# Six-step network of feed-forward blocks and two attention and scan mixers

A Trainium2 kernel in Tile, and a series of changes to it. Each change is traced through the code, then its result is given.

`run` keeps 256 tokens as two 128-row tiles `x` and applies the six entries of `STEPS`, four `ffn` blocks and two mixers. `Stream.load` brings weights in by DMA on the sync queue, and the scalar and vector engines split each into a rounded part `hi` and a remainder `lo`, so that a weight product becomes three partial products. `mixer1` combines windowed attention (`scores`, `window`, `attention`) with a gated scan over four 64-token chunks whose output gathers in the two PSUM tiles `bo`, and `proj` adds the result to `x`. SBUF tiles share slots by tag (`a4`, `b1`, `b2`, `b4`) and PSUM tiles by `ps`, `pa` and `pb`. Tile derives the data dependencies and semaphores, while `order` and `in_turn` add edges of class `NoSync` that only fix issue order.

## The inputs

The reference program's inputs, by name, type and shape:

~~~text
x: float32 [1, 256, 1024]
positions: int32 [1, 256]
pre_norm: float32 [2, 1024]
pre_w_gate: float32 [2, 1024, 2816]
pre_w_up: float32 [2, 1024, 2816]
pre_w_down: float32 [2, 2816, 1024]
mix_norm: float32 [2, 1024]
post_norm: float32 [2, 1024]
post_w_gate: float32 [2, 1024, 2816]
post_w_up: float32 [2, 1024, 2816]
post_w_down: float32 [2, 2816, 1024]
e_w_in: float32 [1, 1024, 3760]
e_conv_w: float32 [1, 4, 2048]
e_conv_b: float32 [1, 2048]
e_dt_bias: float32 [1, 16]
e_a_log: float32 [1, 16]
e_d_skip: float32 [1, 16]
e_ssm_norm: float32 [1, 1024]
e_q_a_norm: float32 [1, 384]
e_w_q_b: float32 [1, 384, 768]
e_kv_a_norm: float32 [1, 256]
e_w_kv_b: float32 [1, 256, 1024]
e_q_norm: float32 [1, 96]
e_k_norm: float32 [1, 96]
e_w_out: float32 [1, 1536, 1024]
o_w_in: float32 [1, 1024, 2320]
o_q_norm: float32 [1, 64]
o_k_norm: float32 [1, 64]
o_sinks: float32 [1, 8]
o_w_gate_b: float32 [1, 16, 256]
o_gate_bias: float32 [1, 256]
o_gla_norm: float32 [1, 128]
o_w_out: float32 [1, 1024, 1024]
~~~

## The kernel

This version passes the check below. Parts that the changes do not touch are left out, as marked.

~~~python
import numpy as np
import concourse.bass as bass
import concourse.tile as tile
from concourse import mybir
dt = mybir.dt
F32 = dt.float32
F32R = dt.float32r
BF16 = dt.bfloat16
I32 = dt.int32
AF = mybir.ActivationFunctionType
ALU = mybir.AluOpType
X = mybir.AxisListType.X
P = 128
S = 256
D = 1024
KT = D // P
FF = 2816
NF = FF // P
G0 = 4
LAG = 6
TURN = 8
EPS = 1e-6
BIG = 1e30
TWO_PI = 2.0 * np.pi
# ... lines 25 to 27 left out
def by_roots(c):
    r = np.roots(c[::-1])
    root, = (float(x.real) for x in r if x.imag == 0)
    pairs = [(1.0, -float(x.real), float(x.imag) ** 2) for x in r if x.imag > 0]
    m = np.sqrt(abs(c[-1]))
    pairs[0] = tuple(float(f * y) for f, y in zip((m, m, m * m), pairs[0]))
    assert c[-1] < 0 and len(pairs) == 4
    return root, pairs
ROOT, PAIRS = by_roots(LOG1P)
ROW = {}
# ... lines 38 to 42 left out
ROW_N = _c
SQ = {n: slice(i * P, (i + 1) * P) for i, n in enumerate(("ident", "u", "u64"))}
def two_pi_parts():
    parts, rest = [], TWO_PI
    for _ in range(3):
        m, e = np.frexp(rest)
        p = float(np.ldexp(np.floor(m * 4096), e - 12))
        parts.append(p)
        rest -= p
    return parts + [rest]
class Stream:
    def __init__(self, nc, pool, flat, raw_bufs, bufs):
        self.nc, self.pool, self.flat = nc, pool, flat
        self.raw_bufs, self.bufs = raw_bufs, bufs
        self.off = 0
        self.n = 0
    def load(self, widths):
        nc = self.nc
        res = []
        for i, x in enumerate(widths):
            raw = self.pool.tile([P, x], F32, tag="raw", name=f"raw{self.n}_{i}", bufs=self.raw_bufs)
            nc.sync.dma_start(out=raw, in_=self.flat[self.off:self.off + P * x].rearrange("(p w) -> p w", w=x))
            self.off += P * x
            hi = self.pool.tile([P, x], F32R, tag="wh", name=f"wh{self.n}_{i}", bufs=self.bufs)
            lo = self.pool.tile([P, x], F32R, tag="wl", name=f"wl{self.n}_{i}", bufs=self.bufs)
            self.cast = nc.scalar.copy(out=hi, in_=raw)
            if i == 0:
                self.first = self.cast
            nc.vector.tensor_tensor(out=lo, in0=raw, in1=hi.bitcast(F32), op=ALU.subtract)
            res.append((hi, lo))
        self.n += 1
        return res
class Net:
    def __init__(self, tc, edge, big, sb, wp, ps, args):
        self.tc, self.nc = tc, tc.nc
        self.edge, self.big, self.sb, self.ps, self.args = edge, big, sb, ps, args
        self.st = Stream(self.nc, wp, args["w"], 4, 8)
        self.k = 0
    def uid(self):
        self.k += 1
        return self.k
    def blk(self, shape, name, dtype=F32, grp="b"):
        size = int(np.prod(shape[1:])) * 4
        tag, bufs = next((t, n) for t, m, n in self.POOLS[grp] if size <= m)
        return self.big.tile(shape, dtype, tag=tag, name=f"{name}_{self.uid()}", bufs=bufs)
    def small(self, shape, name, dtype=F32, bufs=1):
        return self.sb.tile(shape, dtype, tag="s_" + name, name=f"{name}_{self.uid()}", bufs=bufs)
    def bank(self, shape, name):
        return self.ps.tile(shape, F32, tag="ps", name=f"p_{name}_{self.uid()}", bufs=4)
    def sbank(self, shape, name, grp="b"):
        return self.ps.tile(shape, F32, tag="p" + grp, name=f"m_{name}_{self.uid()}", bufs=2)
    tbank = sbank
    def transpose(self, out, in_):
        k = in_.shape[0]
        return self.nc.tensor.transpose(out, in_, self.ident[:k, :k])
    def order(self, later, earlier):
        self.tc.add_manual_dep(later.ins, earlier.ins.name,
                               mybir.DependencyInfo(mybir.DependencyClass.NoSync, mybir.DependencyReason.DATA), reason="order")
    def in_turn(self, run):
        for a, b in zip(run, run[1:]):
            self.order(b, a)
    POOLS = {"a": (("a4", 4096, 9),), "b": (("b1", 1024, 2), ("b2", 2048, 4), ("b4", 4096, 13))}
    def constants(self):
        nc, a = self.nc, self.args
        self.sq = self.sb.tile([P, 3 * P], F32, tag="sq", name="sq", bufs=1)
        nc.gpsimd.dma_start(out=self.sq, in_=a["sq"])
        self.ident = self.sq[:, SQ["ident"]]
        self.mhalf = self.small([P, 8], "mhalf")
        nc.gpsimd.memset(self.mhalf, -0.5)
        self.roots = self.small([P, 4], "roots")
        for i, (_, shift, _) in enumerate(PAIRS):
            nc.gpsimd.memset(self.roots[:, i:i + 1], shift)
    def constants_more(self):
        nc, a = self.nc, self.args
        self.row = self.sb.tile([P, ROW_N], F32, tag="row", name="row", bufs=1)
# ... lines 118 to 132 left out
        self.identb = self.edge.tile([P, P], BF16, tag="identb", name="identb", bufs=1)
# ... lines 134 to 190 left out
    def gain(self, i, queue=None):
        g = self.blk([P, D], f"gain{i}")
        (queue or self.nc.gpsimd).dma_start(out=g, in_=self.args["gains"][i].partition_broadcast(P))
        return g
    def split(self, hi, lo, src):
        self.nc.scalar.copy(out=hi, in_=src)
        self.nc.vector.tensor_tensor(out=lo, in0=src, in1=hi.bitcast(F32), op=ALU.subtract)
    def power(self, out, in_):
        self.pow = self.nc.gpsimd.tensor_tensor(out=out, in0=in_, in1=self.mhalf[:, :in_.shape[1]], op=ALU.pow)
    def new_hT(self):
        return [self.blk([P, 2, 2, S], f"hT{j}", F32R) for j in range(4)]
    @staticmethod
    def hk(hT, k):
        return hT[k // 2][:, k % 2, 0, :], hT[k // 2][:, k % 2, 1, :]
    def norm(self, x, t, g, hT):
# ... lines 206 to 226 left out
        return turned
    def mm_tok(self, out, at, ks, t, w, first, last):
        mm = self.nc.tensor.matmul
        c = slice(t * P, (t + 1) * P)
        for i, k in enumerate(ks):
            ah, al = at(k)
            ah, al = ah[:, c], al[:, c]
            wh, wl = w[i]
            mm(out, ah, wh, start=first and i == 0, stop=False)
            mm(out, al, wh, start=False, stop=False)
            mm(out, ah, wl, start=False, stop=last and i == len(ks) - 1)
    def in_tok(self, out, hT, t, w, n, per):
        for s, (hi, lo) in enumerate(w):
            ww = [(hi[:, j * n:(j + 1) * n], lo[:, j * n:(j + 1) * n]) for j in range(per)]
            self.mm_tok(out, lambda k: self.hk(hT, k), range(per * s, per * s + per), t, ww, s == 0, s == len(w) - 1)
    def in_ch(self, out, hT, w):
        mm = self.nc.tensor.matmul
        hi, lo = w
        for k in range(KT):
            cs = slice(k * P, (k + 1) * P)
            xh, xl = self.hk(hT, k)
            mm(out, hi[:, cs], xh, start=k == 0, stop=False)
            mm(out, hi[:, cs], xl, start=False, stop=False)
            mm(out, lo[:, cs], xh, start=False, stop=k == KT - 1)
    def in_ch2(self, out, hT, w, within=None):
        mm = self.nc.tensor.matmul
        hi, lo = w
        for k in range(KT):
            cs = slice(k * P, (k + 1) * P)
            first = mm(out, hi[:, cs], hT[k // 2][:, k % 2], start=k == 0, stop=k == KT - 1, skip_group_check=True)
            run = [first] + within() if k == 0 and within else []
            second = mm(out[:, 0, :], lo[:, cs], self.hk(hT, k)[0], start=False, stop=k == KT - 1, skip_group_check=True)
            if run:
                self.in_turn(run + [second])
    def proj(self, nk, at, x, scale, after, turn=TURN, lag=LAG):
        nc, st = self.nc, self.st
        after(None, 0)
        acc = [[self.bank([P, 512], "acc") for _ in range(2)] for _ in range(2)]
        def step(k, w, t, halves=(0, 1)):
            ah, al = at(k, t)
            for h in halves:
                s = slice(h * 512, (h + 1) * 512)
                o = acc[t][h]
                first = nc.tensor.matmul(o, ah, w[0][:, s], start=k == 0, stop=False)
                nc.tensor.matmul(o, al, w[0][:, s], start=False, stop=False)
                nc.tensor.matmul(o, ah, w[1][:, s], start=False, stop=k == nk - 1)
                if t and turned and 2 * (k - nk + lag) + h >= turn:
                    self.order(first, turned.pop(0))
        def finish(t, h):
            s = slice(h * 512, (h + 1) * 512)
            nc.vector.scalar_tensor_tensor(out=x[t][:, s], in0=acc[t][h], scalar=scale, in1=x[t][:, s],
                                           op0=ALU.mult, op1=ALU.add)
            return after(t, h) or []
        turned = []
        held, k = [], 0
        while k < nk:
            for w in st.load([D] * min(2, nk - k)):
                step(k, w, 0)
                if k < nk - lag:
                    step(k, w, 1)
                else:
                    held.append((k, w))
                k += 1
        for h in range(2):
# ... lines 291 to 296 left out
    def ffn(self, hT, x, after):
        nc, st = self.nc, self.st
        act = [[self.blk([P, 4, S], f"act{s}{i}", F32R, grp="ab"[s == "l" and i > 1]) for i in range(6)] for s in "hl"]
        n0 = G0 * P
        wg = [s for _ in range(2) for s in st.load([2 * n0, 2 * n0])]
        wu = [s for _ in range(2) for s in st.load([2 * n0, 2 * n0])]
        for t in range(2):
# ... lines 304 to 309 left out
            def turn(t=t, sg=sg):
                tp = self.tbank([P, G0, P], "ffT", "a")
                run = [self.transpose(tp[:, j, :], sg[:, j * P:(j + 1) * P]) for j in range(G0)]
                c = (slice(None), slice(0, G0), slice(t * P, (t + 1) * P))
                self.split(act[0][0][c], act[1][0][c], tp)
                return run
            if t == 0:
                turn()
        for f in range(G0, NF):
            w = st.load([D, D])
            v = self.blk([P, 2, S], "sg")
            for j in range(2):
                b = self.bank([P, 2, S], "gu"[j])
                self.in_ch2(b, hT, w[j], turn if (f, j) == (G0 + 1, 0) else None)
                nc.scalar.copy(out=v[:, j, :], in_=b[:, 1, :])
                nc.vector.tensor_tensor(out=v[:, j, :], in0=v[:, j, :], in1=b[:, 0, :], op=ALU.add)
            sg = v[:, 0, :]
# ... lines 327 to 329 left out
        def at(k, t):
            c = slice(t * P, (t + 1) * P)
            return act[0][k // 4][:, k % 4, c], act[1][k // 4][:, k % 4, c]
        self.proj(NF, at, x, 0.5, after)
    def log1p_exp(self, v, e, name, behind=None):
        nc = self.nc
        first = nc.scalar.activation(out=e, in_=v, func=AF.Abs)
        if behind is not None:
            self.order(first, behind)
        nc.scalar.activation(out=e, in_=e, func=AF.Exp, scale=-1.0)
        acc = self.blk(list(v.shape), name)
        nc.vector.tensor_scalar(out=acc, in0=e, scalar1=LOG1P[-1], scalar2=None, op0=ALU.mult)
        for c in LOG1P[-2::-1]:
            nc.vector.scalar_tensor_tensor(out=acc, in0=acc, scalar=c, in1=e, op0=ALU.add, op1=ALU.mult)
        return acc
    def neg_log1p_exp(self, v, e, name):
        nc = self.nc
        nc.scalar.activation(out=e, in_=v, func=AF.Abs)
        nc.scalar.activation(out=e, in_=e, func=AF.Exp, scale=-1.0)
        acc, sq_ = self.blk(list(v.shape), name), self.blk([P, 2] + list(v.shape[1:]), name + "q")
        sq = [sq_[:, i] for i in range(2)]
        nc.vector.scalar_tensor_tensor(out=acc, in0=e, scalar=-ROOT, in1=e, op0=ALU.add, op1=ALU.mult)
        for i, (scale, _, add) in enumerate(PAIRS):
            q = sq[i % 2]
            nc.scalar.activation(out=q, in_=e, func=AF.Square, scale=scale, bias=self.roots[:, i:i + 1])
            nc.vector.scalar_tensor_tensor(out=acc, in0=q, scalar=add, in1=acc, op0=ALU.add, op1=ALU.mult)
        return acc
    def attend(self, t, pt, v, out):
        nc = self.nc
        o = self.sbank([P, 4, P], "att_o", "a")
        for j in range(4):
            for b in range(t + 1):
                for e in range(2):
                    h = 2 * j + e
                    nc.tensor.matmul(o[64 * e:64 * e + 64, j, :], v(b, h), pt(b, h), start=b == 0, stop=b == t, skip_group_check=True)
        self.split(out[0], out[1], o)
    def normalize(self, p, den, eng=None):
        n, k = p.shape[1:]
        rden = self.small([P, n], f"rden{n}", bufs=2)
        self.nc.vector.reciprocal(out=rden, in_=den)
        (eng or self.nc.gpsimd).tensor_tensor(out=p, in0=p, in1=rden.unsqueeze(2).broadcast_to([P, n, k]), op=ALU.mult)
    def turn_probs(self, p, n, name, behind=None):
        nc = self.nc
        pt = self.blk([P, 8, P], name, grp="a")
        for j in range(2):
            tp = self.tbank([P, 4, P], "pT", "a")
            for i in range(4):
                first = self.transpose(tp[:, i, :], p(4 * j + i))
                if i == 0 and behind is not None:
                    self.order(first, behind)
            if (n + j) % 2:
                nc.vector.tensor_copy(out=pt[:, 4 * j:4 * j + 4, :], in_=tp)
            else:
                self.put = nc.scalar.copy(out=pt[:, 4 * j:4 * j + 4, :], in_=tp)
        return pt
    def conv_silu(self, c, b, out):
        nc = self.nc
        cw = self.conv[:, c, :]
        v = self.small([P, S], "cv", bufs=3)
        nc.scalar.activation(out=v, in_=b, func=AF.Identity, scale=cw[:, 3:4], bias=cw[:, 4:5])
        for s in (1, 2, 3):
            nc.vector.scalar_tensor_tensor(out=v[:, s:], in0=b[:, :S - s], scalar=cw[:, 3 - s:4 - s], in1=v[:, s:],
                                           op0=ALU.mult, op1=ALU.add)
        th = self.small([P, S], "cth", bufs=2)
        self.tanh = nc.scalar.activation(out=th, in_=v, func=AF.Tanh)
        return nc.vector.scalar_tensor_tensor(out=out, in0=th, scalar=1.0, in1=v, op0=ALU.add, op1=ALU.mult)
    def apply_rope(self, out, x, t, which, nh):
        nc = self.nc
        cg, sg = self.rope[which]
        tmp = self.small([P, nh, 2, 16], f"rtmp{nh}")
        for h in range(2):
            shape = [P, nh, 16]
            nc.gpsimd.tensor_tensor(out=out[:, :, h, :], in0=x[:, :, h, :], in1=cg[:, t, h:h + 1, :].broadcast_to(shape), op=ALU.mult)
            nc.gpsimd.tensor_tensor(out=tmp[:, :, h, :], in0=x[:, :, 1 - h, :], in1=sg[:, t, h:h + 1, :].broadcast_to(shape), op=ALU.mult)
        return nc.gpsimd.tensor_tensor(out=out, in0=out, in1=tmp, op=ALU.add)
    def mixer0(self, hT, x, after):
        nc, st, row = self.nc, self.st, self.row
        mm = nc.tensor.matmul
        u = self.sq[:, SQ["u"]]
        w1 = [s for _ in range(2) for s in st.load([800, 800])]
        w2 = [s for _ in range(2) for s in st.load([576, 576])]
# ... lines 411 to 416 left out
        for t in range(2):
# ... lines 418 to 422 left out
            junk = self.small([P, 512], "junk")
            nc.scalar.activation(out=junk[:, :384], in_=pq[:, 16:], func=AF.Square, scale=384.0 ** -0.5, accum_out=ssn[:, t, 0:1])
            nc.scalar.activation(out=junk[:, :256], in_=pk[:, :256], func=AF.Square, scale=1.0 / 16, accum_out=ssn[:, t, 1:2])
            nc.scalar.copy(out=pe[:, t, :], in_=pk[:, 256:])
            squares = nc.scalar.activation(out=junk[:, :32], in_=pk[:, 256:], func=AF.Square, accum_out=ssn[:, t, 2:3])
            nc.vector.tensor_scalar(out=ssn[:, t, 0:2], in0=ssn[:, t, 0:2], scalar1=EPS, scalar2=None, op0=ALU.add)
            self.power(rsn[:, t, :], ssn[:, t, 0:2])
# ... lines 430 to 440 left out
        BC = [self.blk([P, 4, S], n) for n in ("BT", "CT")]
        def xbc(c, out):
            w = st.load([D])[0]
            b = self.bank([P, S], "xbc")
            self.in_ch(b, hT, w)
            return self.conv_silu(c, b, out)
        for i in range(4):
            xbc(8 + i, BC[0][:, i, :])
        wq = st.load([768, 768])
        self.order(st.first, squares)
        wq += st.load([768])
        V = self.blk([P, 2, 8, 64], "V", grp="a")
        qT = [self.blk([96, 8, P], f"qT{t}", grp="a") for t in range(2)]
        kT = [self.blk([96, 8, P], f"kT{t}", grp="a") for t in range(2)]
        sq = self.small([P, 2, 8], "sqs")
        for t in range(2):
            qn = self.blk([P, 8, 96], "qnat", grp="a")
# ... lines 458 to 513 left out
        dts = self.edge.tile([P, 2, 16], F32, tag="dts", name="dts", bufs=1)
# ... lines 515 to 536 left out
        PT = {}
# ... lines 538 to 570 left out
        def decays(t):
# ... lines 572 to 577 left out
            E = [self.blk([P, 8, P], f"E{t}{j}") for j in range(2)]
# ... lines 579 to 596 left out
        def hv(a):
            return a.rearrange("p (h d) -> p h d", d=64)
# ... lines 599 to 613 left out
        def scan(t, E):
            for j in range(2):
                s = slice(512 * j, 512 * j + 512)
                b = self.sbank([P, 8, 64], "yd")
                for i in range(8):
                    h = 8 * j + i
                    mm(b[:, i, :], E[j][:, i, :], xd[t][:, 64 * h:64 * h + 64], start=True, stop=True)
                nc.vector.tensor_tensor(out=xs[t][:, s], in0=b.rearrange("p a b -> p (a b)"), in1=xs[t][:, s], op=ALU.add)
# ... lines 622 to 663 left out
        cols = [(slice(512 * j, 512 * j + 512), slice(8 * j, 8 * j + 8)) for j in range(2)]
        for j, (s, hs) in enumerate(cols):
            nc.gpsimd.tensor_tensor(out=hv(xd[0][:, s]), in0=hv(xd[0][:, s]), in1=dec[:, hs].unsqueeze(2).broadcast_to([P, 8, 64]), op=ALU.mult)
            b = self.sbank([P, 512], "st", "b")
            for g in (2 * j, 2 * j + 1):
                mm(b[:, 256 * (g % 2):256 * (g % 2) + 256], Bn[:, g, :], xd[0][:, 256 * g:256 * g + 256], start=True, stop=True)
            nc.scalar.copy(out=state[:, s], in_=b)
        for j, (s, hs) in enumerate(cols):
            b = self.sbank([P, 512], "yo", "b")
            for g in (2 * j, 2 * j + 1):
                mm(b[:, 256 * (g % 2):256 * (g % 2) + 256], BC[1][:, g, P:], state[:, 256 * g:256 * g + 256], start=True, stop=True)
            off = self.blk([P, 512], "off")
            nc.vector.tensor_tensor(out=hv(off), in0=hv(b), in1=eacs[:, hs].unsqueeze(2).broadcast_to([P, 8, 64]), op=ALU.mult)
            nc.gpsimd.tensor_tensor(out=xs[1][:, s], in0=xs[1][:, s], in1=off, op=ALU.add)
        scan(1, E1)
        gated_norm(1)
        def at(k, t):
            if k < 4:
                return oT[t][:, 0, k, :], oT[t][:, 1, k, :]
            y = yT[t, (k - 4) // 4]
            return y[:, 0, k % 4, :], y[:, 1, k % 4, :]
        self.proj(12, at, x, 1.0, after, lag=8, turn=9)
    def mixer1(self, hT, x, after):
        nc, st, row = self.nc, self.st, self.row
        mm = nc.tensor.matmul
        u64 = self.sq[:, SQ["u64"]]
        gg = self.small([P, 64], "gg")
        nc.vector.tensor_tensor(out=gg, in0=row[:, ROW["swa_q"]], in1=row[:, ROW["swa_k"]], op=ALU.mult)
# ... lines 692 to 694 left out
        V = kv[:, 2, :].rearrange("p (t g d) -> p t g d", t=2, g=2)
# ... lines 696 to 698 left out
        qT_ = self.blk([P, 2, 4, P], "sqT", grp="a")
        qT = [qT_[:, t] for t in range(2)]
        sq = self.small([P, 2, 8], "ssq")
        rk = self.small([P, 2, 2], "srk")
        ga = self.small([P, 2, 16], "ga")
        for t in range(2):
            c = slice(t * P, (t + 1) * P)
            pk, pq = self.bank([P, 272], "kvg"), self.bank([P, 512], "q")
            self.in_tok(pk, hT, t, w1, 272, 2)
            nc.scalar.copy(out=ga[:, t, :], in_=pk[:, 256:])
            tp = self.tbank([16, P], "ga")
            self.transpose(tp, ga[:, t, :])
            nc.scalar.copy(out=gaT[:16, c], in_=tp)
            junk = self.small([P, 512], "junk")
            for g in range(2):
                nc.scalar.activation(out=junk[:, :64], in_=pk[:, 64 * g:64 * g + 64], func=AF.Square, scale=0.125, accum_out=rk[:, t, g:g + 1])
            nc.scalar.copy(out=V[:, t, :, :], in_=pk[:, 128:256].rearrange("p (a b) -> p a b", a=2))
            nc.vector.tensor_scalar(out=rk[:, t, :], in0=rk[:, t, :], scalar1=EPS, scalar2=None, op0=ALU.add)
            self.power(rk[:, t, :], rk[:, t, :])
            kn = self.blk([P, 2, 2, 64], "skn")
            for g in range(2):
                nc.vector.scalar_tensor_tensor(out=kn[:, g, :, :], in0=pk[:, 64 * g:64 * g + 64].unsqueeze(1).broadcast_to([P, 2, 64]),
                                               scalar=rk[:, t, g:g + 1], in1=gg.unsqueeze(1).broadcast_to([P, 2, 64]), op0=ALU.mult, op1=ALU.mult)
            tp = self.tbank([P, 2, P], "kT", "a")
            for g in range(2):
                self.transpose(tp[:, g, :], kn[:, g].rearrange("p a b -> p (a b)"))
            nc.scalar.copy(out=kT[:, :, c], in_=tp)
            self.in_tok(pq, hT, t, w2, 512, 2)
            qn = self.blk([P, 8, 64], "sqn", grp="a")
            junk = self.small([P, 512], "junk")
            nc.scalar.activation(out=junk, in_=pq, func=AF.Square)
            nc.vector.tensor_reduce(out=sq[:, t, :], in_=junk.rearrange("p (a b) -> p a b", a=8), op=ALU.add, axis=X)
            nc.vector.tensor_scalar(out=sq[:, t, :], in0=sq[:, t, :], scalar1=64 * EPS, scalar2=None, op0=ALU.add)
            self.power(sq[:, t, :], sq[:, t, :])
            nc.vector.tensor_tensor(out=qn, in0=pq.rearrange("p (a b) -> p a b", a=8), in1=sq[:, t, :].unsqueeze(2).broadcast_to([P, 8, 64]), op=ALU.mult)
            tp = self.tbank([P, 4, P], "qT", "a")
            for j in range(4):
                self.transpose(tp[:, j, :], qn[:, 2 * j:2 * j + 2, :].rearrange("p a b -> p (a b)"))
            nc.scalar.copy(out=qT[t], in_=tp)
        den = self.small([P, 2, 8], "den")
        mx = self.small([P, 2, 8], "mx")
        es = self.small([P, 2, 8], "es")
        PT = {}
        oT = [self.blk([P, 2, 4, P], f"oT{t}", F32R, grp="a") for t in range(2)]
        def scores(t):
            n = 4 >> t
            kw = P * (t + 1)
            m = 8 // (t + 1)
            pr = [self.blk([P, m, kw], f"p{t}", grp="a") for _ in range(t + 1)]
            dist = self.dist[:, 0, :] if t == 0 else self.dist[:, 1:, :].rearrange("p a b -> p (a b)")
            for jj in range(0, 8 // n, 2):
                bs = [self.sbank([P, n, kw], "sc", "a") for _ in range(2)]
                hs = lambda par, i: jj * n + 2 * i + par
                run = []
                for i in range(n):
                    for par, q in ((1, 0), (1, 1), (0, 0), (0, 1)):
                        p, c = slice(64 * par, 64 * par + 64), slice(64 * q, 64 * q + 64)
                        h = hs(par, i)
                        run.append(mm(bs[par][c, i, :], qT[t][p, h // 2, c], kT[p, h // 4, :kw], start=True, stop=True, skip_group_check=True))
                self.in_turn(run)
                for par in range(2):
                    for i in range(n):
                        h = hs(par, i)
                        o = pr[h // m][:, h % m, :]
                        nc.vector.scalar_tensor_tensor(out=o, in0=dist, scalar=-(2.0 ** -(h + 1)), in1=bs[par][:, i, :], op0=ALU.mult, op1=ALU.add)
            return pr
        def window(t, pr, behind=None):
            m = 8 // (t + 1)
            for i in range(t + 1):
                nc.vector.tensor_reduce(out=mx[:, t, m * i:m * i + m], in_=pr[i], op=ALU.max, axis=X)
            nc.vector.tensor_tensor(out=mx[:, t, :], in0=mx[:, t, :], in1=row[:, ROW["sinks"]], op=ALU.max)
            nc.vector.tensor_tensor(out=es[:, t, :], in0=row[:, ROW["sinks"]], in1=mx[:, t, :], op=ALU.subtract)
            nc.scalar.activation(out=es[:, t, :], in_=es[:, t, :], func=AF.Exp)
            nc.vector.tensor_scalar(out=mx[:, t, :], in0=mx[:, t, :], scalar1=-1.0, scalar2=None, op0=ALU.mult)
            for h in range(8):
                o = pr[h // m][:, h % m, :]
                first = nc.scalar.activation(out=o, in_=o, func=AF.Exp, bias=mx[:, t, h:h + 1], accum_out=den[:, t, h:h + 1])
                if h == 0 and behind is not None:
                    self.order(first, behind)
            nc.vector.tensor_tensor(out=den[:, t, :], in0=den[:, t, :], in1=es[:, t, :], op=ALU.add)
            for j in range(2 * t + 2):
                h, n = 4 * j // (t + 1), 4 // (t + 1)
                self.normalize(pr[h // m][:, h % m:h % m + n, :], den[:, t, h:h + n], nc.vector)
        def attention(t, pr, behind=None):
            m = 8 // (t + 1)
            for kb in range(t + 1):
                PT[t, kb] = self.turn_probs(lambda h: pr[h // m][:, h % m, kb * P:(kb + 1) * P], kb, f"pT{t}{kb}", behind)
            self.attend(t, lambda b, h: PT[t, b][:, h, :], lambda b, h: V[:, b, h // 4, :],
                        (oT[t][:, 0], oT[t][:, 1]))
        pr = [scores(t) for t in range(2)]
        window(0, pr[0])
        attention(0, pr[0])
        window(1, pr[1], self.put)
        b = self.sbank([P, 2, 256], "g")
        for t in range(2):
            mm(b[:, t, :], gaT[:, t * P:(t + 1) * P], self.wg, start=True, stop=True)
        v, e, g_ = [self.blk([P, 2, 256], n) for n in ("gv", "ge", "gg")]
        nc.scalar.copy(out=v, in_=b)
        l1 = self.neg_log1p_exp(v, e, "gl")
        nc.vector.scalar_tensor_tensor(out=g_, in0=v, scalar=0.0, in1=l1, op0=ALU.min, op1=ALU.add)
        def by_ch(name):
            w = st.load([D, D])
            b = self.bank([P, 2, S], name)
            for c in range(2):
                self.in_ch(b[:, c, :], hT, w[c])
            return b
        def by_tok(put):
            w = [s for _ in range(2) for s in st.load([D, D])]
            for t in range(2):
                b = self.bank([P, 512], "tok")
                self.in_tok(b, hT, t, w, 512, 2)
                put(t, b)
        bk, bq = by_ch("gk"), by_ch("gq")
        gv_ = self.blk([P, 2, 512], "gv")
        gv = [gv_[:, t] for t in range(2)]
        by_tok(lambda t, b: nc.scalar.copy(out=gv[t], in_=b))
        n = [P, 2, 4, 64]
        b = self.sbank(n, "cum")
        for c in range(2):
            for t in range(2):
                mm(b[:, c, 2 * t:2 * t + 2, :].rearrange("p a b -> p (a b)"), g_[:, t, c * P:(c + 1) * P], u64, start=True, stop=True)
        cum, left = self.blk(n, "cum"), self.blk(n, "left")
        nc.scalar.copy(out=cum, in_=b)
        nc.vector.tensor_tensor(out=left, in0=cum[:, :, :, 63:64].broadcast_to(n), in1=cum, op=ALU.subtract)
        ex = self.blk([P, 2, 2, S], "gex")
        bl = self.small([P, 2, 4], "bl")
        flat = lambda v: v.rearrange("p c a b -> p c (a b)")
        nc.scalar.activation(out=left, in_=left, func=AF.Exp, scale=1.0 / 16)
        nc.scalar.activation(out=ex[:, 1], in_=flat(cum), func=AF.Exp, scale=-1.0 / 16)
        nc.scalar.activation(out=ex[:, 0], in_=flat(cum), func=AF.Exp, scale=1.0 / 16)
        nc.scalar.activation(out=bl, in_=cum[:, :, :, 63], func=AF.Exp, scale=1.0 / 16)
        kk = self.blk([P, 4, S], "gkk")
        kend, kinv = kk[:, :2], kk[:, 2:]
        qk = self.blk([P, 4, S], "gqk")
        qdec, ken = qk[:, :2], [qk[:, 2 + t] for t in range(2)]
        nc.vector.tensor_tensor(out=kend, in0=bk, in1=flat(left), op=ALU.mult)
        nc.vector.tensor_tensor(out=kinv, in0=bk, in1=ex[:, 1], op=ALU.mult)
        nc.vector.scalar_tensor_tensor(out=qdec, in0=bq, scalar=0.125, in1=ex[:, 0], op0=ALU.mult, op1=ALU.mult)
        tp = self.tbank([P, 2, 2, P], "ken")
        for t in range(2):
            for c in range(2):
                self.transpose(tp[:, t, c, :], kend[:, c, t * P:(t + 1) * P])
        nc.scalar.copy(out=qk[:, 2:].rearrange("p t (c k) -> p t c k", c=2), in_=tp)
        att = self.blk([P, 2, 4, P], "att")
        nc.gpsimd.memset(att, 0.0)
        bs = [self.sbank([P, 4, P], "att") for _ in range(2)]
        run = []
        for t in range(2):
            for i in range(2):
                for par, q in ((1, 0), (1, 1), (0, 0), (0, 1)):
                    p, o = slice(64 * par, 64 * par + 64), slice(64 * q, 64 * q + 64)
                    c = slice(t * P + 64 * q, t * P + 64 * q + 64)
                    run.append(mm(bs[par][o, 2 * t + i, o], kinv[p, i, c], qdec[p, i, c], start=True, stop=True, skip_group_check=True))
        self.in_turn(run)
        for par in range(2):
            for q in range(2):
                o = slice(64 * q, 64 * q + 64)
                nc.vector.copy_predicated(att.rearrange("p t (a b) l -> p (t a) b l", b=2)[o, :, par, o],
                                          u64[o, o].bitcast(I32).unsqueeze(1).broadcast_to([64, 4, 64]), bs[par][o, :, o])
        St_ = self.blk([P, 3, 2, P], "St")
        St = {ch + 1: St_[:, ch] for ch in range(3)}
        kvb = {}
        for chs in ((0, 2), (1,)):
            b = self.sbank([P, len(chs), 2, P], "kv")
            for i, ch in enumerate(chs):
                kvb[ch] = b[:, i]
                t, r = ch // 2, slice(64 * (ch % 2), 64 * (ch % 2) + 64)
                for h in range(4):
                    p = slice(64 * (h % 2), 64 * (h % 2) + 64)
                    last = mm(kvb[ch][p, h // 2, :], ken[t][r, 64 * h:64 * h + 64], gv[t][r, P * h:P * h + P], start=True, stop=True)
        for ch in range(3):
            if ch == 0:
                nc.scalar.copy(out=St[1], in_=kvb[0])
            else:
                for c in range(2):
                    nc.vector.scalar_tensor_tensor(out=St[ch + 1][:, c, :], in0=St[ch][:, c, :], scalar=bl[:, c, ch:ch + 1],
                                                   in1=kvb[ch][:, c, :], op0=ALU.mult, op1=ALU.add)
        attention(1, pr[1], last)
        gate_ = self.blk([P, 2, 512], "ggate")
        gate = [gate_[:, t] for t in range(2)]
        def put_gate(t, b):
            g = gate[t]
            nc.scalar.activation(out=g, in_=b, func=AF.Tanh, scale=0.5)
            nc.vector.scalar_tensor_tensor(out=g, in0=g, scalar=1.0, in1=b, op0=ALU.add, op1=ALU.mult)
            nc.vector.scalar_tensor_tensor(out=g.rearrange("p (h d) -> p h d", h=4), in0=g.rearrange("p (h d) -> p h d", h=4), scalar=0.5,
                                           in1=row[:, ROW["gla"]].unsqueeze(1).broadcast_to([P, 4, P]), op0=ALU.mult, op1=ALU.mult)
        by_tok(put_gate)
        yT = [self.blk([P, 2, 4, P], f"gT{t}", F32R, grp="a") for t in range(2)]
        bo = [self.sbank([P, 2, 2, P], "o") for _ in range(2)]
        half = [slice(0, 64), slice(64, 128)]
        run = []
        for t in range(2):
            for h in range(4):
                run.append(mm(bo[h % 2][:, t, h // 2, :], att[:, t, h, :], gv[t][:, P * h:P * h + P],
                              start=t == 0 and h < 2, stop=False, skip_group_check=True))
        for t in range(2):
            for i in range(2):
                for par, q in ((1, 0), (1, 1), (0, 0), (0, 1)):
                    ch = 2 * t + q
                    if ch:
                        p = half[par]
                        run.append(mm(bo[par][half[q], t, i, :], qdec[p, i, 64 * ch:64 * ch + 64], St[ch][p, i, :], start=False,
                                      stop=True, skip_group_check=True))
        self.in_turn(run)
        for t in range(2):
            b2 = [b[:, t] for b in bo]
            ss = self.small([P, 4], "ssg", bufs=2)
            junk = self.small([P, 512], "junk")
            for h in range(4):
                nc.scalar.activation(out=junk[:, :P], in_=b2[h % 2][:, h // 2, :], func=AF.Square, scale=P ** -0.5, accum_out=ss[:, h:h + 1])
            nc.vector.tensor_scalar(out=ss, in0=ss, scalar1=EPS, scalar2=None, op0=ALU.add)
            self.power(ss, ss)
            on = self.blk([P, 512], "gon")
            for h in range(4):
                s = slice(P * h, P * h + P)
                nc.vector.scalar_tensor_tensor(out=on[:, s], in0=b2[h % 2][:, h // 2, :], scalar=ss[:, h:h + 1], in1=gate[t][:, s], op0=ALU.mult, op1=ALU.mult)
            tp = self.tbank([P, 4, P], "gT", "a")
            for j in range(4):
                self.transpose(tp[:, j, :], on[:, j * P:(j + 1) * P])
            self.split(yT[t][:, 0], yT[t][:, 1], tp)
        def at(k, t):
            a = oT if k < 4 else yT
            return a[t][:, 0, k % 4, :], a[t][:, 1, k % 4, :]
        self.proj(8, at, x, 1.0, after, turn=8, lag=6)
    def run(self, out, steps):
        nc = self.nc
        x = [self.big.tile([P, D], F32, tag=f"x{t}", name=f"x{t}", bufs=1) for t in range(2)]
        nc.sync.dma_start(out=x[0], in_=self.args["x"][:P, :])
        g, hT = self.gain(steps[0][1], nc.scalar), self.new_hT()
        self.constants()
# ... lines 929 to 932 left out
        with self.tc.issue_after(self.pow.ins):
            self.constants_more()
        for i, (what, _) in enumerate(steps):
            hT = self.step(what, hT, x, steps[i + 1][1] if i + 1 < len(steps) else None, out)
    def step(self, what, hT, x, following, out):
        g = nh = None
        if following is not None:
            nh = self.new_hT()
        def after(t, h):
            nonlocal g
            if following is None:
                if t is not None:
                    s = slice(h * 512, (h + 1) * 512)
                    self.nc.scalar.dma_start(out=out[t * P:(t + 1) * P, s], in_=x[t][:, s])
            elif t is None:
                g = self.gain(following)
            elif h:
                return self.norm(x[t], t, g, nh)
        getattr(self, what)(hT, x, after)
        return nh
STEPS = [("ffn", 0), ("mixer0", 1), ("ffn", 2), ("ffn", 3), ("mixer1", 4), ("ffn", 5)]
def program(tc, args, out, steps=STEPS):
    with tc.tile_pool(name="edge", bufs=1) as edge, tc.tile_pool(name="big", bufs=1) as big, \
            tc.tile_pool(name="w", bufs=1) as wp, tc.tile_pool(name="sb", bufs=1) as sb, \
            tc.tile_pool(name="ps", bufs=1, space=bass.MemoryType.PSUM) as ps:
        Net(tc, edge, big, sb, wp, ps, args).run(out, steps)
def by_k(w):
    k, n = w.shape
    return w.reshape(k // P, P, n).transpose(1, 0, 2).reshape(P, -1)
def loads(w, cols):
    a, c, res = by_k(w), 0, []
    for n in cols:
        res.append(a[:, c:c + n])
        c += n
    assert c == a.shape[1]
    return res
def pack_ffn(wg, wu, wd):
    n0 = G0 * P
    res = loads(wg[:, :n0], [2 * n0] * 4) + loads(wu[:, :n0], [2 * n0] * 4)
    for f in range(G0, NF):
        c = slice(f * P, (f + 1) * P)
        res += [by_k(wg[:, c]), by_k(wu[:, c])]
    return res + loads(wd, [D] * NF)
def pack_ch(w, tiles):
    return [by_k(w[:, c * P:(c + 1) * P]) for c in tiles]
def pack_mixer0(w_in, w_q, w_kv, w_out):
    z, xbc, dtw, qa, kv = np.split(w_in, [1024, 3072, 3088, 3472], axis=1)
    xs = list(range(16))
    res = loads(np.concatenate([dtw, qa], axis=1), [800] * 4) + loads(kv, [576] * 4)
    res += pack_ch(xbc, xs[8:12])
    res += loads(w_q, [768] * 3) + pack_ch(xbc, [12]) + loads(w_kv, [D] * 2)
    res += pack_ch(xbc, xs[13:])
    res += pack_ch(xbc, xs[:8])
    res += loads(z[:, :512], [D] * 4) + loads(z[:, 512:], [D] * 4)
    return res + loads(np.concatenate([w_out[1024:], w_out[:1024]], axis=0), [D] * 12)
def pack_mixer1(w_in, w_out):
    q, k, v, gq, gk, gv, ga, gr = np.split(w_in, np.cumsum([512, 128, 128, 256, 256, 512, 16]), axis=1)
    res = loads(np.concatenate([k, v, ga], axis=1), [544] * 4) + loads(q, [D] * 4)
    res += pack_ch(gk, [0, 1]) + pack_ch(gq, [0, 1])
    return res + loads(gv, [D] * 4) + loads(gr, [D] * 4) + loads(w_out, [D] * 8)
def pack(i, what, layer=None):
    if what == "mixer0":
        return pack_mixer0(i["e_w_in"][0], i["e_w_q_b"][0], i["e_w_kv_b"][0], i["e_w_out"][0])
    if what == "mixer1":
        return pack_mixer1(i["o_w_in"][0], i["o_w_out"][0])
    return pack_ffn(*(i[f"{layer[0]}_w_{n}"][layer[1]] for n in ("gate", "up", "down")))
FFN_OF = {0: ("pre", 0), 2: ("post", 0), 3: ("pre", 1), 5: ("post", 1)}
# ... lines 1000 to 1025 left out
def kernel(**inputs):
    import concourse.bacc as bacc
    from concourse.bass_utils import run_bass_kernel_spmd
    arrays = layout(inputs)
    nc = bacc.Bacc("TRN2", target_bir_lowering=False, num_devices=1)
    args = {k: nc.dram_tensor(f"in_{k}", a.shape, dt.from_np(a.dtype), kind="ExternalInput").ap() for k, a in arrays.items()}
    out = nc.dram_tensor("out_0", (S, D), F32, kind="ExternalOutput").ap()
    with tile.TileContext(nc, schedule_with_timeline_sim=True) as tc:
        program(tc, args, out)
    r = run_bass_kernel_spmd(nc, [{f"in_{k}": a for k, a in arrays.items()}], core_ids=[0])
    return r.results[0]["out_0"].reshape(1, S, D)
~~~

## The check

Each version is built for the chip and then run in the instruction-level simulator with its race detector on. The run must end, and the outputs must be finite and agree with the reference within bounds. A version can fail by a data race (a PSUM bank conflict among them), a semaphore race, a deadlock, NaN or inf, wrong values, a read of memory that it has not written, or a refusal by the build. The simulator fills memory that was never written with NaN and refuses most reads of bytes that still belong to an earlier tile. Tile gives a tile its slot at its first write; tiles of one tag take their slots in the order in which the code first writes them, while other ready work may be reordered; a deadlock over slots is found when the kernel is built.

## Change 1, to the kernel above

~~~diff
--- before.py
+++ after.py
@@ -380,7 +380,7 @@
             if (n + j) % 2:
                 nc.vector.tensor_copy(out=pt[:, 4 * j:4 * j + 4, :], in_=tp)
             else:
-                self.put = nc.scalar.copy(out=pt[:, 4 * j:4 * j + 4, :], in_=tp)
+                nc.scalar.copy(out=pt[:, 4 * j:4 * j + 4, :], in_=tp)
         return pt
     def conv_silu(self, c, b, out):
         nc = self.nc
@@ -762,7 +762,7 @@
                         o = pr[h // m][:, h % m, :]
                         nc.vector.scalar_tensor_tensor(out=o, in0=dist, scalar=-(2.0 ** -(h + 1)), in1=bs[par][:, i, :], op0=ALU.mult, op1=ALU.add)
             return pr
-        def window(t, pr, behind=None):
+        def window(t, pr):
             m = 8 // (t + 1)
             for i in range(t + 1):
                 nc.vector.tensor_reduce(out=mx[:, t, m * i:m * i + m], in_=pr[i], op=ALU.max, axis=X)
@@ -772,9 +772,7 @@
             nc.vector.tensor_scalar(out=mx[:, t, :], in0=mx[:, t, :], scalar1=-1.0, scalar2=None, op0=ALU.mult)
             for h in range(8):
                 o = pr[h // m][:, h % m, :]
-                first = nc.scalar.activation(out=o, in_=o, func=AF.Exp, bias=mx[:, t, h:h + 1], accum_out=den[:, t, h:h + 1])
-                if h == 0 and behind is not None:
-                    self.order(first, behind)
+                nc.scalar.activation(out=o, in_=o, func=AF.Exp, bias=mx[:, t, h:h + 1], accum_out=den[:, t, h:h + 1])
             nc.vector.tensor_tensor(out=den[:, t, :], in0=den[:, t, :], in1=es[:, t, :], op=ALU.add)
             for j in range(2 * t + 2):
                 h, n = 4 * j // (t + 1), 4 // (t + 1)
@@ -786,9 +784,9 @@
             self.attend(t, lambda b, h: PT[t, b][:, h, :], lambda b, h: V[:, b, h // 4, :],
                         (oT[t][:, 0], oT[t][:, 1]))
         pr = [scores(t) for t in range(2)]
-        window(0, pr[0])
+        for t in range(2):
+            window(t, pr[t])
         attention(0, pr[0])
-        window(1, pr[1], self.put)
         b = self.sbank([P, 2, 256], "g")
         for t in range(2):
             mm(b[:, t, :], gaT[:, t * P:(t + 1) * P], self.wg, start=True, stop=True)
~~~

The change runs `window` for both token tiles before `attention(0, pr[0])` and removes `self.put` with the ordering edge that held the second window's first per-head exponential behind it. Two things are to be checked: whether `window(1, pr[1])` depends only on finished scores and its own slices of `mx`, `es` and `den`, and whether the `a4` slots still serve `pr`, `PT` and `oT` in first-write order.

`pr = [scores(t) for t in range(2)]` stands above both windows, so every element of `pr[1]` has its writer earlier in the code, and Tile orders the readers behind it. `window(1, pr[1])` touches `mx[:, 1, :]`, `es[:, 1, :]` and `den[:, 1, :]`, the second half of each [P, 2, 8] tile, plus `pr[1]`, the constant `row` and its own `rden` tiles. Nothing in `attention(0, pr[0])` writes these. The removed edge was `NoSync` and carried no data, and the copy once bound to `self.put` is still issued. The first place holds.

`window` works in place: the exponential uses `out=o, in_=o` and `normalize` writes `out=p` over its own input. It therefore first-writes no tile of group `a` and no PSUM tile. From `scores` on, the mixer's first writes of `a4` stay three `pr` tiles, `PT[0, 0]`, `oT[0]`, two `PT` tiles, `oT[1]` and two `yT` tiles. `pr[0]` and `PT[0, 0]` have their last reads in `attention(0, pr[0])`, which leaves the other eight tiles for nine slots, one to spare should `kv`, whose allocation is left out above, take one too.

Verdict: it passes the check.

Result: the version passed the check.

## Change 2, on top of change 1

~~~diff
--- before.py
+++ after.py
@@ -871,7 +871,6 @@
                 for c in range(2):
                     nc.vector.scalar_tensor_tensor(out=St[ch + 1][:, c, :], in0=St[ch][:, c, :], scalar=bl[:, c, ch:ch + 1],
                                                    in1=kvb[ch][:, c, :], op0=ALU.mult, op1=ALU.add)
-        attention(1, pr[1], last)
         gate_ = self.blk([P, 2, 512], "ggate")
         gate = [gate_[:, t] for t in range(2)]
         def put_gate(t, b):
@@ -887,8 +886,10 @@
         run = []
         for t in range(2):
             for h in range(4):
-                run.append(mm(bo[h % 2][:, t, h // 2, :], att[:, t, h, :], gv[t][:, P * h:P * h + P],
-                              start=t == 0 and h < 2, stop=False, skip_group_check=True))
+                for q in (1, 0):
+                    o = half[q]
+                    run.append(mm(bo[h % 2][o, t, h // 2, :], att[o, t, h, o], gv[t][o, P * h:P * h + P], start=True,
+                                  stop=t + q == 0, skip_group_check=True))
         for t in range(2):
             for i in range(2):
                 for par, q in ((1, 0), (1, 1), (0, 0), (0, 1)):
@@ -914,6 +915,7 @@
             for j in range(4):
                 self.transpose(tp[:, j, :], on[:, j * P:(j + 1) * P])
             self.split(yT[t][:, 0], yT[t][:, 1], tp)
+        attention(1, pr[1], run[-1])
         def at(k, t):
             a = oT if k < 4 else yT
             return a[t][:, 0, k % 4, :], a[t][:, 1, k % 4, :]
~~~

The change moves `attention(1, ...)` after the loop that writes `yT`, and splits each `att` by `gv` matmul into two 64-row diagonal blocks, each with `start=True`. Two things are to be checked: whether every `start=False` matmul into `bo` finds the written-bits of its columns still set by the block it adds to, and whether the `a4` slots suffice with `yT` written before the second tile's `PT`.

Each `bo` tile is [P, 2, 2, P] in fp32, 2 KiB per partition, one bank. The Trainium skill's page "PSUM — Partial Sum Buffer" says that a first matmul clears the written-bits of the whole bank over its quadrants. Each 64-row half takes four `start=True` blocks, so only the last one's columns keep their bits. Eight of the twelve `start=False` matmuls would overwrite their block instead of adding.

In group `a`, `pr[1]`, `PT`, `oT` and `yT` need two tiles each, eight of nine slots, with one left should `kv`, whose allocation is left out above, take one too. That place holds.

The block with `t = 1, h = 2, q = 1` has stationary rows 64 to 127 and writes partitions 64 to 127 of `bo[0]`. Four matmuls stand between it and the first `par, q = 0, 1` state matmul, whose stationary rows are 0 to 63 and whose output is the same half of `bo[0]`. These are different row tiles of one 64-by-64 mode, which that page says collide unless synchronised. `self.in_turn(run)` adds only `NoSync` edges. The race stops the run before any sum is compared.

Verdict: it fails with a data race.

Result: the version failed with a data race.

~~~text
PsumBankConflict: PSUM bank conflict (core 0): PE WRITE(m_o_629_7808) and the earlier PE WRITE(m_o_629_7808) both use PSUM bank 0, partitions 64-95, and nothing orders them: the earlier instruction is PE instruction #4305 and engine PE is only synchronized with PE instructions through #4279. PSUM collision: two Tensor Engine matmuls from different row tiles (stationary operands at SBUF partitions 64 and 0, tiling mode 64x64) write the same PSUM bank quadrant (partitions 64-127 and 64-127) without ordering. The PE array runs different row tiles of one tiling mode concurrently; on trn2 this is NRT error 1004 (PSUM_COLLISION) at 4 or more fp32 columns per matmul and silently wrong sums at 1-2 columns. Order the two with a semaphore wait, or put them on different banks. (neuron-cc's scheduler fences such pairs, in a pass concourse does not run; Tile serializes the accesses to each PSUM bank.)
[cut]
~~~

## Change 3, on top of change 1

~~~diff
--- before.py
+++ after.py
@@ -792,8 +792,9 @@
             mm(b[:, t, :], gaT[:, t * P:(t + 1) * P], self.wg, start=True, stop=True)
         v, e, g_ = [self.blk([P, 2, 256], n) for n in ("gv", "ge", "gg")]
         nc.scalar.copy(out=v, in_=b)
-        l1 = self.neg_log1p_exp(v, e, "gl")
-        nc.vector.scalar_tensor_tensor(out=g_, in0=v, scalar=0.0, in1=l1, op0=ALU.min, op1=ALU.add)
+        l1 = self.log1p_exp(v, e, "gl")
+        nc.vector.scalar_tensor_tensor(out=g_, in0=v, scalar=0.0, in1=l1, op0=ALU.min, op1=ALU.subtract)
+        nc.vector.tensor_scalar(out=g_, in0=g_, scalar1=1.0 / 16, scalar2=None, op0=ALU.mult)
         def by_ch(name):
             w = st.load([D, D])
             b = self.bank([P, 2, S], name)
@@ -816,7 +817,7 @@
             for t in range(2):
                 mm(b[:, c, 2 * t:2 * t + 2, :].rearrange("p a b -> p (a b)"), g_[:, t, c * P:(c + 1) * P], u64, start=True, stop=True)
         cum, left = self.blk(n, "cum"), self.blk(n, "left")
-        nc.scalar.copy(out=cum, in_=b)
+        nc.vector.tensor_copy(out=cum, in_=b)
         nc.vector.tensor_tensor(out=left, in0=cum[:, :, :, 63:64].broadcast_to(n), in1=cum, op=ALU.subtract)
         ex = self.blk([P, 2, 2, S], "gex")
         bl = self.small([P, 2, 4], "bl")
~~~

The change computes the gate logarithm with `log1p_exp` and a subtraction, multiplies `g_` by 1/16, and copies `cum` out of PSUM on the vector engine. Two things are to be checked: whether the sign of `l1` from `log1p_exp` matches `ALU.subtract`, and whether the factor 1/16 is applied exactly once between `g_` and the exponentials that fill `left`, `ex` and `bl`.

`log1p_exp` runs Horner steps over `LOG1P` and returns `e` times that polynomial. `neg_log1p_exp` builds the same polynomial from `by_roots(LOG1P)`, with leading factor `m * m`, the absolute value of `c[-1]`, under `assert c[-1] < 0`; it returns the negative. The version it starts from adds that negative to `min(v, 0)`, and the change subtracts the positive. The sign matches `ALU.subtract`.

The new `tensor_scalar` multiplies `g_` by 1/16. `cum` is a matmul of `g_` with `u64`, and `left` is a difference of `cum` values, so both carry that 1/16. The vector copy of `b` alters nothing in them. The four `AF.Exp` activations that fill `left`, `ex[:, 1]`, `ex[:, 0]` and `bl` still have `scale=1.0 / 16` or `scale=-1.0 / 16`.

The exponents are therefore divided by 256. A summed gate of -16 should decay by exp(-1), about 0.37, and decays by exp(-1/16), about 0.94. `kend`, `kinv`, `qdec` and the `St` recurrence all take these factors, so old tokens weigh too much and the output has wrong values.

Verdict: it gives wrong values.

Result: the version gave wrong values.

~~~text
output 0 (1, 256, 1024): relative error 3.295e-01 (under 2e-2 is asked for); farthest at (0, 180, 496): 38.9219856262207 for -4.9988112449646
~~~

## Change 4, on top of change 1

~~~diff
--- before.py
+++ after.py
@@ -346,8 +346,7 @@
         nc = self.nc
         nc.scalar.activation(out=e, in_=v, func=AF.Abs)
         nc.scalar.activation(out=e, in_=e, func=AF.Exp, scale=-1.0)
-        acc, sq_ = self.blk(list(v.shape), name), self.blk([P, 2] + list(v.shape[1:]), name + "q")
-        sq = [sq_[:, i] for i in range(2)]
+        acc, *sq = [self.blk(list(v.shape), name) for _ in range(3)]
         nc.vector.scalar_tensor_tensor(out=acc, in0=e, scalar=-ROOT, in1=e, op0=ALU.add, op1=ALU.mult)
         for i, (scale, _, add) in enumerate(PAIRS):
             q = sq[i % 2]
~~~

The change has `neg_log1p_exp` allocate `acc` and its two square buffers as three separate tiles of the shape of `v`, instead of `acc` plus one double-sized tile. Two things are to be checked: whether each `Square` into a reused `sq` tile follows the read of its previous contents, and whether the four `b2` slots can serve `v`, `e`, `acc`, both `sq` tiles and `g_` in first-write order.

`by_roots` asserts four pairs, so `q = sq[i % 2]` names the first tile at `i` 0 and 2 and the second at 1 and 3. The vector step of `i` reads `q` into `acc`, and the `Square` of `i + 2` writes the same tile. Tile tracks that write after the read, so the reuse itself is ordered.

`v` is [P, 2, 256], 2048 bytes per partition, so `blk` gives `v`, `e`, `acc`, both `sq` tiles and `g_` the tag `b2` with 4 slots. In first-write order the copy into `v`, `AF.Abs` into `e`, the `-ROOT` step into `acc` and the first `Square` take all four.

The `Square` at `i = 1` needs a fifth slot for the second `sq`, and it reads `e` itself. `acc` is still to be updated by the vector step of `i = 1`, which reads that missing tile. The first `sq` is used again at `i = 2`, whose vector step needs that `acc`. `v` is released only after the step that writes `g_` from the finished `acc`. Every release waits for the fifth tile, so the build deadlocks.

Verdict: it deadlocks.

Result: the version deadlocked.

~~~text
DeadlockException: Deadlock detected!
Tile gl_605_7446 (needed by I-7450, InstActivation from kernel.py::353) is waiting for a slot of tag 'b2' of pool 'big' (bufs=4); all of that tag's slots are held by ge_601_7439, gl_603_7444, gl_604_7445, gv_600_7438.
Tile p_acc_648_7918 (needed by I-7934, InstMatmult from kernel.py::270) is waiting for a slot of tag 'ps' of pool 'ps' (bufs=4); all of that tag's slots are held by p_gk_606_7469, p_gq_607_7530, p_tok_633_7796, p_tok_634_7824.
Tile wh146_0_8138 (needed by I-8140, InstTensorCopy from kernel.py::68) is waiting for a slot of tag 'wh' of pool 'w' (bufs=8); all of that tag's slots are held by wh142_0_7924, wh142_1_7930, wh143_0_7960, wh143_1_7966, wh144_0_7984, wh144_1_7990, wh145_0_8008, wh145_1_8014.
[cut]
~~~
